# A change to a kernel

A Trainium2 kernel in raw Bass. Each change is traced through the code before it is run; then its result is given, and at the end why.

## The inputs

From the reference program:

~~~python
D_MODEL = 1024
BATCH = 1
SEQ = 256
DEPTH = 1
CHUNK = 64
EPS = 1e-6
GLA_HEADS = 4
GLA_DK = 128
GLA_DV = 128
GLA_LOWRANK = 16
GLA_TAU = 16.0
GLA_QK = GLA_HEADS * GLA_DK
GLA_V = GLA_HEADS * GLA_DV
SGU_GROUPS = 4
SGU_GROUP_DIM = 128
SGU_BLOCK = 128
SGU_W = SGU_GROUPS * SGU_GROUP_DIM
PEER_HEADS = 8
PEER_DKEY = 256
PEER_NKEYS = 128
PEER_TOPK = 16
PEER_EXPERTS = PEER_NKEYS * PEER_NKEYS
PEER_TOKEN_BLOCK = 128
IN_COLS = (GLA_QK, GLA_QK, GLA_V, GLA_V, GLA_LOWRANK, SGU_W, SGU_W, D_MODEL, D_MODEL)
IN_WIDTH = sum(IN_COLS)
ATTN_HEADS = 8
ATTN_QK_DIM = 32
ATTN_V_DIM = 2 * ATTN_QK_DIM
ATTN_WIDTH = ATTN_HEADS * ATTN_V_DIM
Q_BLOCK = 128
SSM_HEADS = 16
SSM_HEAD_DIM = 64
SSM_WIDTH = SSM_HEADS * SSM_HEAD_DIM
SSM_GROUPS = 2
SSM_HEADS_PER_GROUP = SSM_HEADS // SSM_GROUPS
SSM_STATE = 128
CONV_WIDTH = 4
CHUNK_2 = 128
MIX_WIDTH = ATTN_WIDTH + SSM_WIDTH
D_FF = 2816
Q_COLS = ATTN_HEADS * 2 * ATTN_QK_DIM
K_COLS = ATTN_HEADS * 2 * ATTN_QK_DIM
def setup_inputs(seed=0):
    out = dict(first_inputs(seed))
    for name, value in second_inputs(seed + 1).items():
        if name != "x":
            out[name + "_2"] = value
    return out
def setup_inputs(seed=0):
    import zlib
    import numpy as np
    out = dict(_drawn_inputs(seed))
    spreads = {}
    factors = {'gla_norm_g': 7.925,
     'sgu_ln_g': 11.824,
     'sgu_ln_b': 11.82,
     'sgu_b': 8.311,
     'lambda_q1_2': 8.0,
     'lambda_k1_2': 6.248,
     'lambda_k2_2': 45.925,
     'attn_subln_g_2': 3.068,
     'conv_b_2': 3.429,
     'ffn2_post_g_2': 3.571,
     'norm2_g': 2.829}
    for name, (base, spread) in spreads.items():
        noise = np.random.default_rng([zlib.crc32(name.encode()), seed]).standard_normal(out[name].shape)
        drawn = base * np.exp(spread * noise) if base else spread * noise
        out[name] = __import__('jax').numpy.asarray(drawn.astype(out[name].dtype))
    for name, factor in factors.items():
        out[name] = (out[name] * factor).astype(out[name].dtype)
    return out
~~~

## The kernel

This version passes the check below. Parts that the changes do not touch are left out, as marked.

~~~python
import math
from contextlib import ExitStack
import concourse.bass as bass
from concourse import mybir
P = 128
T, D = 256, 1024
NT, NK = T // P, D // P
RING = 3
PART = 1024
ITEM = 2 * PART
NBUF = 3
EPS = 1e-6
# ... lines 13 to 15 left out
SPARSE = 96
# ... lines 17 to 31 left out
SSM_H, SSM_G, SSM_P = 16, 2, 64
XC = 12
CONVW = 4
# ... lines 35 to 49 left out
S_MIX = S_FFA + 3 * NF
S_XB, S_AQ, S_AK, S_AV, S_ZZ = (S_MIX + 4 * n for n in (0, 3, 4, 5, 6))
# ... lines 52 to 64 left out
def _part(main=None, other=None):
    global _parts, _counted
    if main is None and other is None:
# ... lines 68 to 132 left out
_use(("cum", "act"), *[(f"ss{i}", "act") for i in range(4)], ("cb", "dve"))
_by_feature("ak0", "ak1", "dve", "dve")
_use(*[(f"ss{i}", "act") for i in range(4, 8)])
for _r in range(4):
    _use(*[(f"at{i}", "dve") for i in range(4 * _r, 4 * _r + 4)])
# ... lines 138 to 151 left out
MAIN_AT = {name: i for i, (name, _) in enumerate(MAIN)}
# ... lines 153 to 179 left out
for _name, _k in TSTAGES:
    for _j in range(_k):
        _i = T_AT[_name] + _j
        if _name in FOUR_BANKS:
            T_BANK.append((6, 7, 4, 5)[(_j + 2 * (_name == "yb")) % 4])
        elif _name == "ffa":
            T_BANK.append(_j)
        elif _name == "ext":
            T_BANK.append((4, 5, 0, 1)[_j])
        else:
            T_BANK.append(SSM_BANKS[_j] if _name == "ssm" else 6 + _i % 2)
STREAMS = {"n1": (0, "norm1"), "ya": (0, "gla"), "yb": (4, None), "mg": (0, None), "n2": (0, "norm2"),
           "ffa": (0, "ffa"), "mix": (0, "mix"), "att": (0, "subln"), "ssm": (0, "ssm"), "ffb": (0, "ffb")}
STREAM_AT, _n = {}, 0
for _name, _k in TSTAGES:
    if _name in STREAMS:
        STREAM_AT[_name] = _n
        _n += _k
def reader_of(stage, j):
    return {"pt": 1, "ext": 0}.get(stage, (T_AT[stage] + j) % 2)
def reads_upto(i, who):
    return sum(1 for _, e in MAIN[:i + 1] if e == who)
def program(nc, x, panels1, experts, peer_u, peer_v, ffa, panels2, ffb, cols, conv_cols, w_low, w_gate_up, w_sgu, k12,
            w_dt, row_ln, row_post, row_small, row_lam, out):
    f32 = mybir.dt.float32
    u32 = mybir.dt.uint32
    ALU = mybir.AluOpType
    ACT = mybir.ActivationFunctionType
    AX = mybir.AxisListType.X
    f32r = mybir.dt.float32r
    bf16 = mybir.dt.bfloat16
    ctx = ExitStack()
    with ctx:
        def sb(name, shape, dt=f32):
            return ctx.enter_context(nc.sbuf_tensor(name, shape, dt))
        def sem(name):
            return ctx.enter_context(nc.semaphore(name))
        raw = sb("raw", [P, RING, ITEM])
        weights_at = nc.sbuf_base
        whi = sb("whi", [P, NBUF, PART], f32r)
# ... lines 220 to 226 stand in the diff
        xt_plain = nc.alloc_sbuf_tensor_at("xt_plain", [P, 2 * NK * T], f32, offset=xt_at)
        XTh, XTl = XT[:, :, 0, :], XT[:, :, 1, :]
        HAh, HAl = sb("HAh", [P, 2, T], f32r), sb("HAl", [P, 2, T], f32r)
        sel = sb("sel", [P, 3, T])
        i1T, i2T, gT = sel[:, 0], sel[:, 1], sel[:, 2]
        ident = sb("ident", [P, P])
        C = sb("C", [P, NCOLS + 2])
        small = sb("small", [P, 24])
        nst = small[:, 0:20].rearrange("p (a n) -> p a n", a=2)
        warm = [small[:, 20 + n:21 + n] for n in range(4)] + [C[:, NCOLS:NCOLS + 1]]
        eps = C[:, NCOLS + 1:NCOLS + 2]
        ps = ctx.enter_context(nc.psum_tensor("ps", [P, 8, 512], f32))
        hst = arena[:, P * T - 64:].rearrange("p (a b n) -> p a b n", a=2, b=2)
        def col(name, k=0):
            a, n = COLS[name]
            k = k % n if n == 1 else k
            assert k < n
            return C[:, a + k:a + k + 1]
        class Cut:
            def __init__(self, at=0):
                self.at = at
            def __call__(self, *dims):
                n = math.prod(dims)
                v = arena[:, self.at:self.at + n]
                self.at += n
                assert self.at <= P * T - 64, self.at
                if len(dims) == 2:
                    v = v.rearrange("p (a b) -> p a b", a=dims[0])
                if len(dims) == 3:
                    v = v.rearrange("p (a b c) -> p a b c", a=dims[0], b=dims[1])
                return v
        QP_AT = 2 * D
        CONST_AT = 28096
        TAIL_AT = 29440
        WORK_AT = P * TD
        cut = Cut()
        XN = cut(NT, D)
        Kk, V, R, SU, SV = (cut(NT, 512) for _ in range(5))
        GA, GB = cut(NT, D), cut(NT, D)
        L, ZA, O, OSQ = (cut(NT, 512) for _ in range(4))
# ... lines 267 to 271 left out
        cut = Cut(QP_AT)
        QP = cut(16, T)
        cut = Cut(CONST_AT)
# ... lines 275 to 281 left out
        assert cut.at <= TAIL_AT
        G = Cut()(P, TD)
        cut = Cut(WORK_AT)
        XF = cut(NK, TD)
        XROWS = Cut(cut.at)(3, D)
# ... lines 287 to 290 left out
        IOTA = cut(P)
        PST = cut(NT, PEER_H)
        assert cut.at <= CONST_AT
        SEL = Cut(WORK_AT + NK * TD + D + 2 * 16 * P)(SPARSE)
        OT = Cut(WORK_AT + NK * TD + 3 * D)(NK, T)
        cut = Cut(CONST_AT)
        IDF, GS = cut(16, TOPK), cut(NT, P)
        IA, IB = cut(P), cut(P)
        CIA = cut(P).bitcast(u32)
        assert cut.at <= CONST_AT + P + 512 + T
        cut = Cut(TAIL_AT)
        BEST = cut(NT, P)
        CI = cut(NT, P).bitcast(u32)
        CAND = cut(2, 256)
        I1S, I2S = cut(NT, P), cut(NT, P)
        HS, AS = cut(PICKS), cut(PICKS)
        ROWS = cut(PICKS).bitcast(u32)
        GATES = Cut(TAIL_AT)(PICKS)
        DG = Cut(cut.at)(NT, P)
        PICK = cut(TOPK * P // 2).bitcast(bf16).rearrange("p (j n) -> p j n", j=TOPK)
        cut = Cut()
        XN2 = cut(NT, D)
        XRAW = cut(XC, T + CONVW - 1)
        XBC = cut(XC, T)
        Z = cut(NT, D)
        AQ, AK = cut(4, T), cut(4, T)
        AV = cut(NT, 512)
        XS, XD = cut(NT, D), cut(NT, D)
        PR = cut(4, 4, 384)
        AOUT = cut(NT, 512)
        YOFF = cut(D)
        BM = cut(2, P)
        CB = cut(4, P)
        MLE, MGT = cut(P), cut(P)
        DB = cut(384)
        WD = cut(NK, SSM_H)
        DT, DU, AD = cut(NT, SSM_H), cut(NT, SSM_H), cut(NT, SSM_H)
        ECUM = cut(3, SSM_H)
        SMALL = cut(3, SSM_H)
        LAM = cut(4, AT_D)
        LS = cut(8)
# ... lines 332 to 344 stand in the diff
        ASQ = prf[:, 3072:4096].rearrange("p (t n) -> p t n", t=NT)
        SSQ = Z
        HID, HAf = sel[:, 0:2], sel[:, 2]
        RSB, RSB2 = YOFF[:, 0:T], prf[:, 0:T]
        SQUARES = [Z, Cut(at_aout - 13312)(NT, D)]
        FG = XBC.rearrange("p c t -> p (c t)")[:, 0:D]
        ONE1 = [xt_plain[:, PART * b:PART * b + PART].rearrange("p (j c) -> p j c", j=ONES) for b in range(2)]
        ONE2 = xt_plain[:, ITEM:2 * ITEM].rearrange("p (b j c) -> p b j c", b=2, j=ONES)
        GATHERED = [t[:, b, :] for t in (hi_plain, lo_plain) for b in range(NBUF)]
        slot_ready = [sem(f"slot_ready{s}") for s in range(RING)]
        part_hi, part_lo, part_used = sem("part_hi"), sem("part_lo"), sem("part_used")
        xt_hi, xt_lo = sem("xt_hi"), sem("xt_lo")
        x_in = [sem(f"x_in{tt}") for tt in range(NT)]
        cols_in, low_in, consts_in, rows_in = sem("cols_in"), sem("low_in"), sem("consts_in"), sem("rows_in")
        final_in, post_in, mix_in, out_done = sem("final_in"), sem("post_in"), sem("mix_in"), sem("out_done")
        pool_const, pool_const2 = sem("pool_const"), sem("pool_const2")
        dve_step, act_step, dve_hidden = sem("dve_step"), sem("act_step"), sem("dve_hidden")
        main_done = sem("main_done")
        main_read = {"act": sem("main_read_act"), "dve": sem("main_read_dve")}
        t_done = sem("t_done")
        t_read = [sem("t_read_0"), sem("t_read_1")]
        norm_sq, norm_ms, norm_sd, norm_out = sem("norm_sq"), sem("norm_ms"), sem("norm_sd"), sem("norm_out")
        x_new, x_half, x_piece = sem("x_new"), sem("x_half"), sem("x_piece")
        yf_ready, rs_ready, rs_spread = sem("yf_ready"), sem("rs_ready"), sem("rs_spread")
        gla_abs, gla_ln, gla_l, gla_e = sem("gla_abs"), sem("gla_ln"), sem("gla_l"), sem("gla_e")
        gla_kd, gla_state = sem("gla_kd"), sem("gla_state")
        head_ms, head_sd = sem("head_ms"), sem("head_sd")
        ya_ready, vn_ready, yb_ready, merged, masked = (sem("ya_ready"), sem("vn_ready"), sem("yb_ready"),
                                                        sem("merged"), sem("masked"))
        top_shift, top_exp, sel_ready = sem("top_shift"), sem("top_exp"), sem("sel_ready")
        xf_ready, row_in, rows_ready = sem("xf_ready"), sem("row_in"), sem("rows_ready")
        xrow_ready, xrows_ready, sel_made = sem("xrow_ready"), sem("xrows_ready"), sem("sel_made")
        row_here = [sem(f"row_here{s}") for s in range(BUFS)]
        row_used, row_gelu, dots_done = sem("row_used"), sem("row_gelu"), sem("dots_done")
        turned_first, turned_second, tails_moved = sem("turned_first"), sem("turned_second"), sem("tails_moved")
        hot_ready, one_ready, one_scaled = sem("hot_ready"), sem("one_ready"), sem("one_scaled")
        beside_ones, beside_done = sem("beside_ones"), sem("beside_done")
        gate_mm, gate_out, gate_mul = sem("gate_mm"), sem("gate_out"), sem("gate_mul")
        gate_sum = sem("gate_sum")
        h_done, gelu_done, a_used = sem("h_done"), sem("gelu_done"), sem("a_used")
        small_split = sem("small_split")
        gu_done, silu_done, fa_ready, fa_used = sem("gu_done"), sem("silu_done"), sem("fa_ready"), sem("fa_used")
        fa_first = sem("fa_first")
        dt_abs, dt_ln, ad_ready = sem("dt_abs"), sem("dt_ln"), sem("ad_ready")
# ... lines 389 to 391 left out
        ta_ready, xd_ready, xds_ready, att_sq = sem("ta_ready"), sem("xd_ready"), sem("xds_ready"), sem("att_sq")
        w_ready, ssm_gated, ssm_sq, ssm_y = sem("w_ready"), sem("ssm_gated"), sem("ssm_sq"), sem("ssm_y")
        def bank(name):
            return ps[:, MAIN_BANK[MAIN_AT[name]]]
        def claim(pe, name):
            i = before_in(MAIN_BANK, MAIN_AT[name])
            if i is not None:
# ... lines 399 to 409 left out
        def t_claim(pe, stage, j):
            i = before_in(T_BANK, T_AT[stage] + j)
            if i is not None:
# ... lines 413 to 455 left out
        def rest_part(eng, p):
            eng.wait_ge(part_hi, p + 1)
            eng.tensor_tensor(low_weights(p), half(item_of(p), p % 2), whi[:, buf(p), :].bitcast(f32),
                              ALU.subtract).then_inc(part_lo, 1)
        block = ctx.enter_context(nc.Block())
        @block.sync
        def _(sp):
# ... lines 463 to 477 left out
            def load(item, src):
                before = before_in(ITEM_SLOT, item)
                if before is not None:
# ... lines 481 to 497 left out
            sp.dma_start(FG, row_post[0:1, :].broadcast_to([P, D])).then_inc(final_in, 16)
# ... lines 499 to 507 left out
        def _(pool):
# ... lines 509 to 518 left out
            pool.affine_select(out=MDEC, in_=MDEC, compare_op=ALU.is_gt, fill=0.0, base=0,
                               pattern=[[-1, P]], channel_multiplier=1).then_inc(pool_const, 1)
            pool.wait_ge(pool_const, 8)
            pool.affine_select(out=MDEC[:, 0:CH], in_=MDEC[:, 0:CH], compare_op=ALU.is_ge, fill=0.0, base=CH - 1,
                               pattern=[[0, CH]], channel_multiplier=-1).then_inc(pool_const, 1)
            pool.affine_select(out=C2[:, 0:1], in_=C2[:, 0:1], compare_op=ALU.is_ge, fill=0.0, base=CH - 1,
                               pattern=[[0, 1]], channel_multiplier=-1).then_inc(pool_const, 1)
            pool.affine_select(out=C2[:, 1:2], in_=C2[:, 1:2], compare_op=ALU.is_ge, fill=0.0, base=-CH,
                               pattern=[[0, 1]], channel_multiplier=1).then_inc(pool_const, 1)
            pool.wait_ge(rows_in, 16 * 3)
            for g in range(4):
                pool.affine_select(out=WS[:, g, 0:CH], in_=WS[:, g, 0:CH], compare_op=ALU.is_ge, fill=0.0,
                                   base=CH - 1, pattern=[[0, CH]], channel_multiplier=-1).then_inc(masked, 1)
            pool.wait_ge(merged, 4)
            pool.wait_ge(part_lo, S_WQ + 2)
            for p in range(S_WQ + 2, S_EXP):
                rest_part(pool, p)
            pool.wait_ge(main_done, MAIN_AT["sc7"] + 1)
            pool.memset(G[:, FIRST:FIRST + BESIDE, :], 1.0).then_inc(beside_ones, 1)
            pool.wait_ge(rows_ready, 1)
            for n in range(2 * PICKS):
                if n >= BUFS:
                    pool.wait_ge(row_used, n - BUFS + 1)
                pool.indirect_dma_start(
                    out=GATHERED[n % BUFS], out_offset=None, in_=(peer_u, peer_v)[n // PICKS][:, :],
                    in_offset=bass.IndirectOffsetOnAxis(ap=ROWS[:, n % PICKS:n % PICKS + 1], axis=0))\
                    .then_inc(row_here[n % BUFS], 16)
            pool.wait_ge(x_new, 2)
            pool.memset(MLE, 1.0).then_inc(pool_const2, 1)
            pool.memset(MGT, 1.0).then_inc(pool_const2, 1)
            pool.memset(XRAW[:, :, 0:CONVW - 1], 0.0).then_inc(pool_const2, 1)
            pool.iota(DB[:, 0:P], pattern=[[1, P]], base=0, channel_multiplier=-1,
                      allow_small_or_imprecise_dtypes=True).then_inc(pool_const2, 1)
            pool.iota(DB[:, P:384], pattern=[[1, T]], base=-P, channel_multiplier=-1,
                      allow_small_or_imprecise_dtypes=True).then_inc(pool_const2, 1)
            pool.wait_ge(pool_const2, 5)
            pool.affine_select(out=MLE, in_=MLE, compare_op=ALU.is_ge, fill=0.0, base=0,
                               pattern=[[1, P]], channel_multiplier=-1).then_inc(pool_const2, 1)
            pool.affine_select(out=MGT, in_=MGT, compare_op=ALU.is_gt, fill=0.0, base=0,
                               pattern=[[-1, P]], channel_multiplier=1).then_inc(pool_const2, 1)
            pool.affine_select(out=DB[:, 0:P], in_=DB[:, 0:P], compare_op=ALU.is_ge, fill=-1e32, base=0,
# ... lines 560 to 565 stand in the diff
                for _ in range(n):
                    pe.matmul(out[:, 0:P], ident[:, :], ident[:, :], start=True, stop=True)
            def transposes(stage, srcs, norm=None, waits=None, pieces=None, scales=None, pairs=None, keep={}):
                for j in pairs or range((len(srcs) + 3) // 4):
                    t_claim(pe, stage, j)
                    keep_busy(t_bank(stage, j), keep.get(j, 0))
                    if waits is not None:
                        pe.wait_ge(*waits(j))
                    four = list(enumerate(srcs[4 * j:4 * j + 4]))
                    for n, (q, s) in enumerate(four[0::2] + four[1::2]):
                        if norm is not None and j == 0 and n in (0, 2):
                            pe.wait_ge(norm_out, 2 * norm + n // 2 + 1)
                        if pieces is not None and j % 2 == 0 and n in (0, 2):
                            pieces(j + n // 2)
                        if scales is None:
                            last = pe.transpose(t_bank(stage, j)[:, P * q:P * q + P], s, ident[:, :])
                        else:
                            last = pe.matmul(t_bank(stage, j)[:, P * q:P * q + P], s, scales[:, q % 2, :], start=True,
                                             stop=True)
                    last.then_inc(t_done, 1)
            def tile_transposes(stage, src, arrive, scales=None, order=range(NT), keep={}):
                pairs = dict(TSTAGES)[stage]
                for j in range(pairs):
                    t_claim(pe, stage, j)
                for tt in order:
                    for j in range(pairs):
                        keep_busy(t_bank(stage, pairs - 1 if (tt, j) == (1, 2) else 0)[:, P:2 * P], keep.get((tt, j), 0))
                        arrive(tt, j // 2)
                        for q in range(2):
                            c = slice(P * (2 * q + tt), P * (2 * q + tt) + P)
                            k = 2 * j + q
                            if scales is None:
                                last = pe.transpose(t_bank(stage, j)[:, c], src[:, tt, P * k:P * k + P], ident[:, :])
                            else:
                                last = pe.matmul(t_bank(stage, j)[:, c], src[:, tt, P * k:P * k + P], scales[:, tt, :],
                                                 start=True, stop=True)
                        if tt == order[-1]:
                            last.then_inc(t_done, 1)
            def tiles(src, n):
                return [src[:, tt, P * k:P * k + P] for k in range(n) for tt in range(NT)]
            def products(out, stationary, moving, w_moving, start, stop):
                (xh, xl, x3), (wh, wl) = (stationary, moving) if w_moving else (moving, stationary)
                for n, (w, x) in enumerate(((wh, xh), (wh, xl), (wl, x3))):
# ... lines 609 to 665 left out
            def wide_panel(names, p, chunks, start=True, order=range(4), claims=False, ends=True, acts=stream_acts):
                for n, k in enumerate(chunks):
# ... lines 668 to 707 left out
            def spread_scales(i, out):
                for tt in range(NT):
                    last = pe.matmul(out[:, P * tt:P * tt + P], nst[:, i % 2, 8 + tt:9 + tt].broadcast_to([P, P]),
# ... lines 711 to 757 left out
            for tt in range(NT):
                for j, name in enumerate((f"oe{tt}", f"oo{tt}")):
# ... lines 760 to 866 left out
            for c in range(P):
# ... lines 868 to 870 left out
                for k in range(NK):
                    at = T * (k % 2) + SPARSE
                    last = pe.matmul(t_bank("ffa", k // 2)[:, at:at + TD], w[:, P * k:P * k + P], G[:, c, :], start=False,
# ... lines 874 to 896 left out
            def feed_forward(s0, base, outs, between=None):
# ... lines 898 to 901 left out
                def gate_up(f, p, lo, b, wait_bank=True, spread=False, between=None):
# ... lines 903 to 912 left out
                    if between is not None:
# ... lines 914 to 956 left out
            turn_back(1)
            keep_busy(ps[:, 6], 2)
            new_stream("ffa")
            feed_forward(S_FFA, 0, [f"fa{i}" for i in range(4)], between=lambda: (turn_back(2), turn_back(3)))
            tile_transposes("mix", X, lambda tt, hf: pe.wait_ge(x_piece, 2 * tt + hf + 1), keep=PIECES)
            new_stream("mix")
            pe.wait_ge(small_split, 2)
            claim(pe, "dt")
            keep_busy(bank("dt"), 5)
            for k in range(NK):
                chunk_in(k)
                c = slice(SSM_H * k, SSM_H * k + P)
                last = products(bank("dt")[:, 0:T], (HAh[:, 0, c], HAl[:, 0, c]),
                                (XTh[:, k], XTl[:, k], XTh[:, k]), False, k == 0, k == NK - 1)
            last.then_inc(main_done, 1)
            claim(pe, "xb0")
            claim(pe, "xb2")
            for c in range(2):
                pe.wait_ge(part_lo, S_XB + c + 1)
                u_part(bank("xb0")[:, T * c:T * c + T], S_XB + c).then_inc(main_done if c else part_used, 1)
                if c == 0:
                    pe.wait_ge(rs_ready, 3)
                    spread_scales(1, bank("xb2"))
            read_out(pe, "dt")
            t_claim(pe, "dtt", 0)
            for tt in range(NT):
                last = pe.transpose(t_bank("dtt", 0)[:, SSM_H * tt:SSM_H * tt + SSM_H],
                                    DTT[0:SSM_H, P * tt:P * tt + P], ident[0:SSM_H, 0:SSM_H])
            last.then_inc(t_done, 1)
            for j in range(1, 6):
                by_feature([f"xb{j}"], S_XB + 2 * j)
            by_feature(["aq0", "aq1"], S_AQ)
            transposes("xs", [XBC[:, k, P * tt:P * tt + P] for k in range(8) for tt in range(NT)],
                       waits=lambda j: (conv_silu, j + 1))
            pe.wait_ge(conv_silu, 5)
            transposes("bm", [XBC[:, 8 + g, 0:P] for g in range(2)])
            pe.wait_ge(ad_ready, 1)
            pe.wait_ge(pool_const2, 9)
            claim(pe, "cum")
            for n, (m, c) in enumerate(((MLE, 0), (MLE, 1), (MGT, 0))):
# ... lines 997 to 1008 stand in the diff
            claim(pe, "cb")
            for c in range(2):
                for g in range(2):
                    last = pe.matmul(bank("cb")[:, P * (2 * c + g):P * (2 * c + g) + P],
                                     XBC[:, 8 + g, P * c:P * c + P], XBC[:, 10 + g, P * c:P * c + P], start=True,
                                     stop=True)
            last.then_inc(main_done, 1)
            by_feature(["ak0", "ak1"], S_AK)
            between_tokens(1)
            read_out(pe, "ak1")
            for i in range(16):
                r, g = i // 4, i % 4
                claim(pe, f"at{i}")
                rows = slice(AT_D * g, AT_D * g + AT_D)
                pe.matmul(bank(f"at{i}")[:, 0:P], AQ[rows, r, 0:P], AK[rows, r, 0:P], start=True, stop=True)
                pe.matmul(bank(f"at{i}")[:, P:384], AQ[rows, r, P:T], AK[rows, r, :], start=True,
                          stop=True).then_inc(main_done, 1)
                if g == 3:
                    token_part(["av0", "av1"], S_AV, r)
            def within_tokens(c):
                pe.wait_ge(w_ready, 2 * c + 2)
                pe.wait_ge(xd_ready, c + 1)
                for g in range(2):
                    name = f"yd{2 * c + g}"
                    claim(pe, name)
                    for j in range(8):
                        h = 8 * g + j
                        last = pe.matmul(bank(name)[:, SSM_P * j:SSM_P * j + SSM_P], W[c][:, h, :],
                                         XD[:, c, SSM_P * h:SSM_P * h + SSM_P], start=True, stop=True)
                    last.then_inc(main_done, 1)
            by_token(["zz0", "zz1"], S_ZZ)
            within_tokens(0)
            pe.wait_ge(xds_ready, 1)
            for g in range(2):
                claim(pe, f"st{g}")
                pe.matmul(bank(f"st{g}"), BM[:, g, :], XDS[:, 512 * g:512 * g + 512], start=True,
                          stop=True).then_inc(main_done, 1)
            read_out(pe, "av1")
            probabilities = [PR[:, h // 2, 2 * (h % 2), P * j:P * j + P] for h in range(AT_H) for j in range(3)]
            normalised = lambda j: (att_a, (4 * j + 3) // 6 + 1)
# ... lines 1049 to 1082 left out
        def _(act):
            steps = [0]
            parts = [0]
            def split_to(p):
                for q in range(parts[0], p + 1):
                    round_part(act, q)
                parts[0] = max(parts[0], p + 1)
# ... lines 1090 to 1103 left out
            def link(ins):
                steps[0] += 1
                ins.then_inc(act_step, 1)
                act.wait_ge(act_step, steps[0])
# ... lines 1108 to 1112 left out
            def norm_squares(i, parts, arrive=None):
                squares = (XN if i == 0 else SQUARES[i % 2]).rearrange("p t d -> p (t d)")
                for n, part in enumerate(parts):
                    if arrive:
                        arrive[n]()
                    w = part.shape[-1]
                    act.activation(squares[:, w * n:w * n + w], part, ACT.Square,
# ... lines 1120 to 1134 left out
            def tile_stats(i, parts, arrive):
                squares = SQUARES[i % 2].rearrange("p t d -> p (t d)")
                for n, part in enumerate(parts):
                    arrive[n]()
                    act.activation(squares[:, 512 * n:512 * n + 512], part, ACT.Square,
# ... lines 1140 to 1148 left out
            def turned(stage, pairs, dst, gain=None):
                for j in t_mine(1, stage, pairs):
                    turned_pair(stage, j)
                    for q in range(2):
                        k = 2 * j + q
                        last = act.activation(dst[:, k, :], t_bank(stage, j)[:, T * q:T * q + T], ACT.Copy,
                                              scale=1.0 if gain is None else gain(k))
# ... lines 1156 to 1174 left out
            act.dma_start(LNG, row_ln[0:1, :].broadcast_to([P, 512])).then_inc(rows_in, 16)
            act.dma_start(LNB, row_ln[1:2, :].broadcast_to([P, 512])).then_inc(rows_in, 16)
# ... lines 1177 to 1226 left out
            act.dma_start(XROWS[:, 0, :], row_post[4:5, :].broadcast_to([P, D])).then_inc(row_in, 16)
# ... lines 1228 to 1314 left out
            def mixing_loads():
                act.dma_start(PG, row_post[1:2, :].broadcast_to([P, D])).then_inc(post_in, 16)
                act.dma_start(WD, w_dt).then_inc(mix_in, 16)
                act.dma_start(CONV, conv_cols).then_inc(mix_in, 16)
                act.dma_start(SMALL, row_small.rearrange("(o a) n -> o a n", o=1).broadcast_to([P, 3, SSM_H]))\
                   .then_inc(mix_in, 16)
                act.dma_start(LAM, row_lam.rearrange("(o a) n -> o a n", o=1).broadcast_to([P, 4, AT_D]))\
                   .then_inc(mix_in, 16)
            def feed_forward(s0, base):
# ... lines 1324 to 1332 left out
                if base:
                    act.dma_start(PG, row_post[3:4, :].broadcast_to([P, D])).then_inc(post_in, 16)
# ... lines 1335 to 1371 left out
            act.dma_start(PG, row_post[2:3, :].broadcast_to([P, D])).then_inc(post_in, 16)
            def conv_first(j):
                split_to(S_XB + 2 * j + 4)
                read_out(act, f"xb{j}")
                for c in range(2 * j, 2 * j + 2):
                    last = act.activation(XBC[:, c, :], XRAW[:, c, CONVW - 1:], ACT.Identity,
                                          scale=CONV[:, c, CONVW - 1:CONVW], bias=CONV[:, c, CONVW:CONVW + 1])
# ... lines 1379 to 1399 left out
            split_to(S_AQ + 3)
# ... lines 1401 to 1407 left out
            read_done(act.activation(ECUM, b[:, 0:3 * SSM_H].rearrange("p (a h) -> p a h", a=3), ACT.Exp))
            def decays(c):
                for q in range(4):
                    b = take(f"ss{4 * c + q}")
# ... lines 1412 to 1418 left out
            for r in range(4):
                split_to(S_AV + r + 2 + max(r - 1, 0))
                act.wait_ge(att_max, r + 1)
                for i in range(4 * r, 4 * r + 4):
                    g = i % 4
                    for tt, seg in enumerate((slice(0, P), slice(P, 384))):
# ... lines 1425 to 1478 left out
        def _(dve):
            steps = [0]
            parts = [0]
            def split_to(p):
                for q in range(parts[0], p + 1):
                    if not pooled(q):
                        rest_part(dve, q)
                parts[0] = max(parts[0], p + 1)
# ... lines 1487 to 1500 left out
            def link(ins):
                steps[0] += 1
                ins.then_inc(dve_step, 1)
                dve.wait_ge(dve_step, steps[0])
# ... lines 1505 to 1555 left out
            def turned(stage, pairs, dst, gain=None):
                for j in t_mine(0, stage, pairs):
                    turned_pair(stage, j)
                    for q in range(2):
                        k = 2 * j + q
                        src = t_bank(stage, j)[:, T * q:T * q + T]
                        if gain is None:
# ... lines 1563 to 1566 left out
            def stream_lo(stage, pairs=None):
                c0, gain = STREAMS[stage]
                for j in pairs or range(dict(TSTAGES)[stage]):
                    turned_pair(stage, j)
                    dve.wait_ge(xt_hi, STREAM_AT[stage] + j + 1)
                    for q in range(2):
# ... lines 1573 to 1576 left out
                        last = dve.scalar_tensor_tensor(lo, t_bank(stage, j)[:, T * q:T * q + T],
                                                        col(gain, k) if gain else 1.0, hi.bitcast(f32), ALU.mult,
                                                        ALU.subtract)
                    last.then_inc(xt_lo, 1)
            def small_parts(src, n):
                w = src.rearrange("p k c -> p (k c)").unsqueeze(1).broadcast_to([P, n, P])
                hi, lo = (part[:, 0, 0:P * n].rearrange("p (a c) -> p a c", a=n) for part in (HAh, HAl))
                link(dve.tensor_copy(hi, w))
                dve.tensor_tensor(lo, w, hi.bitcast(f32), ALU.subtract).then_inc(small_split, 1)
# ... lines 1586 to 1598 left out
            for j in range(2):
                b = take(f"q{j}")
                read_done(dve.scalar_tensor_tensor(QT[:, 2 * j:2 * j + 2, :], b.rearrange("p (c t) -> p c t", c=2),
                                                   float(P) ** -0.5, RSB1.unsqueeze(1).broadcast_to([P, 2, T]),
# ... lines 1603 to 1609 left out
            for name, dst in (("k", Kk), ("v", V)):
                for tt in range(NT):
                    if name == "k" and tt == 0:
                        split_to(6)
                        dve.wait_ge(gla_ln, 1)
                        dve.tensor_tensor(L, L, ZA, ALU.subtract).then_inc(gla_l, 1)
# ... lines 1616 to 1633 left out
            for tt in range(NT):
                for j, name in enumerate((f"oe{tt}", f"oo{tt}")):
# ... lines 1636 to 1649 left out
            for tt in range(NT):
                ins = dve.tensor_scalar(SV[:, tt, :], SV[:, tt, :], MV[:, tt, 0:1], rs[:, tt:tt + 1], ALU.subtract,
# ... lines 1652 to 1654 left out
            link(dve.tensor_tensor(SV, SV, LNG.unsqueeze(1).broadcast_to([P, NT, 512]), ALU.mult))
            dve.tensor_tensor(SV, SV, LNB.unsqueeze(1).broadcast_to([P, NT, 512]), ALU.add).then_inc(vn_ready, 1)
# ... lines 1657 to 1664 left out
            link(dve.tensor_tensor(o8, o8, rs.unsqueeze(2).broadcast_to([P, 8, P]), ALU.mult))
# ... lines 1666 to 1767 left out
            def top_heads(i, tt):
# ... lines 1769 to 1772 left out
                for n, h in enumerate(heads):
                    ins = dve.tensor_tensor(CAND[:, n, :].rearrange("p (a b) -> p a b", a=TOPK),
                                            VAL[:, tt, 2 * h, :].unsqueeze(2).broadcast_to(sq),
                                            VAL[:, tt, 2 * h + 1, :].unsqueeze(1).broadcast_to(sq), ALU.add)
# ... lines 1777 to 1780 left out
            def picks(tt):
# ... lines 1782 to 1787 left out
                for side, (rank, dst) in enumerate(((IA, I1S), (IB, I2S))):
                    rank = rank.rearrange("p (h k) -> p h k", h=PEER_H)
                    idf = IDF.rearrange("p (h s) k -> p h s k", s=2)[:, :, side, :]
                    for j in range(TOPK):
                        ins = dve.scalar_tensor_tensor(PICK[:, j, :].rearrange("p (n k) -> p n k", k=TOPK), rank, float(j),
                                                       idf[:, :, j:j + 1].broadcast_to(ranks3), ALU.is_equal, ALU.mult)
# ... lines 1794 to 1802 left out
            for m in range(3):
                part = slice(32 * m, 32 * m + 32)
                ins = dve.scalar_tensor_tensor(ROWS[SPARSE:P, part], first[part, SPARSE:P], float(NKEYS), second[part, SPARSE:P],
# ... lines 1806 to 1812 left out
            dve.tensor_tensor(gs, best, best[:, :, 0:1].broadcast_to([P, NT * PEER_H, TOPK]), ALU.subtract)\
# ... lines 1814 to 1820 left out
            dve.tensor_tensor(gs, gs, pst.unsqueeze(2).broadcast_to([P, NT * PEER_H, TOPK]), ALU.mult)\
# ... lines 1822 to 1825 left out
            for m in range(3):
                part = slice(32 * m, 32 * m + 32)
                dve.tensor_copy(GATES[SPARSE:P, part], gates[part, SPARSE:P])
# ... lines 1829 to 1842 left out
            def hots(out, idx, g, n):
                shape = [P, n, P]
                t = SPARSE + g * ONES
                return dve.tensor_tensor(out, IOTA.unsqueeze(1).broadcast_to(shape),
                                         idx[:, t:t + n].unsqueeze(2).broadcast_to(shape), ALU.is_equal)
# ... lines 1848 to 1907 left out
            def feed_forward(s0, base):
# ... lines 1909 to 1932 left out
                def up_parts(f, b, wait_used=True, copied=5):
# ... lines 1934 to 1938 left out
                    dve.tensor_tensor(HAl[:, b, :], HAf, HAh[:, b, :].bitcast(f32), ALU.subtract)\
# ... lines 1940 to 1946 left out
                def last_times_up(f, b):
# ... lines 1948 to 1954 left out
                    dve.tensor_tensor(HAl[:, b, first], HAf[:, first], HAh[:, b, first].bitcast(f32), ALU.subtract)\
# ... lines 1956 to 1958 left out
                    dve.tensor_tensor(HAl[:, b, second], HAf[:, second], HAh[:, b, second].bitcast(f32), ALU.subtract)\
# ... lines 1960 to 1976 left out
                if not base:
                    for tt, done in enumerate((x_half, x_new)):
# ... lines 1979 to 1984 left out
                with dve.Fori(1, NF // 2 - 2, 1) as i:
                    for s in range(2):
                        f, p = i * 2 + s, s0 + 2 + 3 * s
                        for j in range(3):
                            q = p + j
                            dve.wait_ge(part_hi, f * 3 + (s0 + 3 + j))
                            dve.tensor_tensor(wlo[:, buf(q), :], half(item_of(q), q % 2),
                                              whi[:, buf(q), :].bitcast(f32), ALU.subtract).then_inc(part_lo, 1)
# ... lines 1993 to 2025 left out
            norm_root(5)
            dve.sem_inc(rs_ready, 1)
            split_to(S_XB + 2)
            dve.wait_ge(rs_spread, 3)
            link(dve.tensor_copy(RSB2, bank("xb2")[:, 0:T]))
            dve.wait_ge(mix_in, 16 * 4)
            b = take("dt")
            read_done(dve.tensor_tensor(DTT[0:SSM_H, :], b[0:SSM_H, 0:T], RSB2[0:SSM_H, :], ALU.mult))
            turned_pair("dtt", 0)
            link(dve.tensor_tensor(DT, t_bank("dtt", 0)[:, 0:2 * SSM_H].rearrange("p (t h) -> p t h", t=NT),
                                   SMALL[:, 0, :].unsqueeze(1).broadcast_to([P, NT, SSM_H]), ALU.add))
            dve.sem_inc(t_read[T_AT["dtt"] % 2], 1)
            dve.scalar_tensor_tensor(DU, DT, -1.0, DT, ALU.mult, ALU.max).then_inc(dt_abs, 1)
            link(dve.tensor_scalar(DT, DT, 0.0, None, ALU.max))
            lam = LAM.rearrange("p (a b) n -> p a b n", a=2)
            link(dve.tensor_tensor(lam[:, :, 0, :], lam[:, :, 0, :], lam[:, :, 1, :], ALU.mult))
            dve.tensor_reduce(LS[:, 0:2], lam[:, :, 0, :], AX, ALU.add).then_inc(lam_sum, 1)
            two = RSB2.unsqueeze(1).broadcast_to([P, 2, T])
            def conv_rows(j):
                b = take(f"xb{j}")
                read_done(dve.tensor_tensor(XRAW[:, 2 * j:2 * j + 2, CONVW - 1:], b.rearrange("p (c t) -> p c t", c=2),
                                            two, ALU.mult))
                split_to(S_XB + 2 * j + 4)
            def conv(j):
                read_out(dve, f"xb{j}")
                dve.wait_ge(conv_begun, j + 1)
                for w in range(CONVW - 1):
                    for c in range(2 * j, 2 * j + 2):
                        ins = dve.scalar_tensor_tensor(XBC[:, c, :], XRAW[:, c, w:w + T], CONV[:, c, w:w + 1],
                                                       XBC[:, c, :], ALU.mult, ALU.add)
                    if w < CONVW - 2:
                        link(ins)
                ins.then_inc(conv_out, 1)
            dve.wait_ge(pool_const2, 9)
            conv_rows(0)
            conv(0)
            split_to(S_XB + 5)
            conv_rows(1)
            conv(1)
            split_to(S_XB + 7)
            dve.wait_ge(dt_ln, 1)
# ... lines 2067 to 2073 stand in the diff
            for j in range(2, 6):
# ... lines 2075 to 2084 stand in the diff
                    read_done(dve.scalar_tensor_tensor(dst[:, 2 * j:2 * j + 2, :], b.rearrange("p (c t) -> p c t", c=2),
                                                       scale, two, ALU.mult, ALU.mult))
            def weights(c):
                after(f"ss{4 * c + 3}")
                for g in range(2):
                    w = W[c][:, 8 * g:8 * g + 8, :]
                    dve.tensor_tensor(w, w, CB[:, 2 * c + g, :].unsqueeze(1).broadcast_to([P, 8, P]), ALU.mult)\
                       .then_inc(w_ready, 1)
            def by_head(t):
                return t.rearrange("p (h n) -> p h n", h=SSM_H)
            def over_head(t):
                return t.unsqueeze(2).broadcast_to([P, SSM_H, SSM_P])
            heads("aq", AQ, float(AT_D) ** -0.5)
            after("cum")
            for c in range(2):
                dve.tensor_tensor(by_head(XD[:, c, :]), by_head(XS[:, c, :]), over_head(DT[:, c, :]), ALU.mult)\
                   .then_inc(xd_ready, 1)
            dve.wait_ge(pool_const2, 9)
            b = take("cb")
            read_done(dve.tensor_tensor(CB, b.rearrange("p (a l) -> p a l", a=4),
                                        MLE.unsqueeze(1).broadcast_to([P, 4, P]), ALU.mult))
            after("cb")
            weights(0)
            for c in range(2):
                ins = dve.tensor_tensor(by_head(XSKIP[:, c, :]), by_head(XS[:, c, :]), over_head(SMALL[:, 2, :]), ALU.mult)
                if c == 0:
                    split_to(S_AK + 2)
            link(ins)
            heads("ak", AK, 1.0)
            pr = PR.rearrange("p r g n -> p (r g) n")
            split_to(S_AV + 1)
            for r in range(4):
                for i in range(4 * r, 4 * r + 4):
                    g = i % 4
                    h = 2 * r + g // 2
                    dve.wait_ge(main_done, MAIN_AT[f"at{i}"] + 1)
                    b = bank(f"at{i}")
                    read_done(dve.scalar_tensor_tensor(PR[:, r, g, :], DB, 2.0 ** (-8.0 * (h + 1) / AT_H), b[:, 0:384],
                                                       ALU.mult, ALU.add))
                if r == 3:
                    split_to(S_AV + 5)
                read_out(dve, f"at{4 * r + 3}")
# ... lines 2127 to 2130 left out
            def normalise(r):
# ... lines 2132 to 2137 left out
                for i in (4 * r + 1, 4 * r + 3):
                    for tt, seg in enumerate(segs):
# ... lines 2140 to 2142 left out
                for i in (4 * r, 4 * r + 2):
                    for tt, seg in enumerate(segs):
# ... lines 2145 to 2161 left out
            for g in range(2):
                b = arrived(dve, f"yo{g}")
                e = ECUM[:, 1, 8 * g:8 * g + 8].unsqueeze(2).broadcast_to([P, 8, SSM_P])
# ... lines 2165 to 2177 left out
            for tt in range(NT):
                b = take(f"ao{tt}")
                ins = dve.tensor_tensor(AOUT[:, tt, :].rearrange("p (h v) -> p h v", h=AT_H),
                                        b.rearrange("p (h v) -> p h v", h=AT_H),
                                        rs[:, 8 * tt:8 * tt + 8].unsqueeze(2).broadcast_to([P, AT_H, AT_V]), ALU.mult)
# ... lines 2183 to 2208 left out
def kernel(**inputs):
# ... lines 2210 to 2233 left out
    def ffn(n):
# ... lines 2235 to 2237 left out
        steps = np.concatenate([gu[1:-3], down[:-4]], axis=1).reshape(-1, P, PART)
        return items(np.concatenate([gu[0], steps, gu[-3:].reshape(-1, P, PART), down[-4:, 0]]))
# ... lines 2240 to 2248 left out
    conv_cols = np.concatenate([a["conv_w_2"][0].reshape(CONVW, XC, P).transpose(2, 1, 0),
                                a["conv_b_2"][0].reshape(XC, P).T[:, :, None]], axis=2)
    arrays = {
# ... lines 2252 to 2258 left out
        "w_dt": w2[:, 4096:4112].reshape(NK, P, SSM_H).transpose(1, 0, 2),
# ... lines 2260 to 2273 left out
~~~

## The check

Each version is built for the chip and then run in the instruction-level simulator with its race detector on. The run must end, and the outputs must be finite and agree with the reference within bounds. A version can fail by a data race, a semaphore race, a deadlock, NaN or inf, wrong values, a read of memory that it has not written, or a refusal by the build. The simulator fills memory that was never written with NaN and refuses most reads of bytes that still belong to an earlier tile.

## Change 1, to the kernel above

~~~diff
--- before.py
+++ after.py
@@ -220,7 +220,10 @@
         wlo = sb("wlo", [P, NBUF, PART], f32r)
         hi_plain = nc.alloc_sbuf_tensor_at("hi_plain", [P, NBUF, PART], f32, offset=weights_at)
         lo_plain = nc.alloc_sbuf_tensor_at("lo_plain", [P, NBUF, PART], f32, offset=weights_at + 4 * NBUF * PART)
+        arena_at = nc.sbuf_base
         arena = sb("arena", [P, P * T])
+        ROUND_AT = 8224
+        arena_r = nc.alloc_sbuf_tensor_at("arena_r", [P, P * T - ROUND_AT], f32r, offset=arena_at + 4 * ROUND_AT)
         X = sb("X", [P, NT, D])
         xt_at = nc.sbuf_base
         XT = sb("XT", [P, NK, 2, T], f32r)
@@ -332,13 +335,25 @@
         AMAX, ASUM = cut(16, 2), cut(16, 2)
         PG = cut(D)
         SSTATE = cut(2, 512)
+        at_ta0 = cut.at
         TA0 = cut(SSM_H, P)
         CONV = cut(XC, CONVW + 1)
         DTT = cut(T)
+        ADL = cut(NT, SSM_H)
+        def rounded(n, at=None):
+            at = cut.at if at is None else at
+            cut.at = max(cut.at, at + n)
+            return arena_r[:, at - ROUND_AT:at - ROUND_AT + n]
+        adh = rounded(NT * SSM_H)
+        ADH = adh.bitcast(f32).rearrange("p (t h) -> p t h", t=NT)
+        after_gt = rounded(P)
         prf = PR.rearrange("p a b c -> p (a b c)")
         AT = Cut(2048)(24, P)
         at_aout = 2048 + XC * (T + CONVW - 1) + XC * T + 2048 + 2048 + 1024 + 4096 + 6144
-        TA = [TA0, Cut(at_aout)(SSM_H, P)]
+        at_z = 2048 + XC * (T + CONVW - 1) + XC * T
+        at_pr = at_aout - 6144
+        TA = [[rounded(SSM_H * P, at) for at in ats]
+              for ats in ((at_ta0, at_z), (at_aout, at_pr + 3072))]
         W = [XN2.rearrange("p a b -> p (a b)").rearrange("p (h s) -> p h s", h=SSM_H), TA0]
         XDS = Cut(2048)(D)
         XSKIP = XBC[:, 0:8, :].rearrange("p c t -> p (c t)").rearrange("p (a d) -> p a d", a=NT)
@@ -560,6 +575,15 @@
                                pattern=[[-1, P]], channel_multiplier=1).then_inc(pool_const2, 1)
             pool.affine_select(out=DB[:, P:384], in_=DB[:, P:384], compare_op=ALU.is_ge, fill=-1e32, base=P,
                                pattern=[[-1, T]], channel_multiplier=1).then_inc(pool_const2, 1)
+            pool.wait_ge(pool_const2, 9)
+            pool.tensor_copy(after_gt, MGT).then_inc(pool_const2, 1)
+            pool.wait_ge(ad_ready, 1)
+            for c in range(2):
+                for part, steps in zip(TA[c], (ADH, ADL)):
+                    pool.tensor_tensor(part.rearrange("p (h l) -> p h l", h=SSM_H),
+                                       MLE.unsqueeze(1).broadcast_to([P, SSM_H, P]),
+                                       steps[:, c, :].unsqueeze(2).broadcast_to([P, SSM_H, P]), ALU.mult)\
+                        .then_inc(ta_ready, 1)
         @block.tensor
         def _(pe):
             def keep_busy(out, n):
@@ -997,12 +1021,13 @@
                 last = pe.matmul(bank("cum")[:, SSM_H * n:SSM_H * n + SSM_H], m, AD[:, c, :], start=True, stop=True)
             last.then_inc(main_done, 1)
             def between_tokens(c):
-                pe.wait_ge(ta_ready, c + 1)
+                pe.wait_ge(pool_const2, 10)
+                pe.wait_ge(ta_ready, 2 * c + 2)
                 for q in range(4):
                     claim(pe, f"ss{4 * c + q}")
-                    for j in range(4):
-                        last = pe.matmul(bank(f"ss{4 * c + q}")[:, P * j:P * j + P], TA[c][:, 4 * q + j, :], MLE,
-                                         start=True, stop=True)
+                    for n, part in enumerate(TA[c]):
+                        last = pe.matmul(bank(f"ss{4 * c + q}"), after_gt, part[:, 512 * q:512 * q + 512],
+                                         start=n == 0, stop=n == 1)
                     last.then_inc(main_done, 1)
             between_tokens(0)
             pe.wait_ge(conv_silu, 6)
@@ -2067,7 +2092,9 @@
             link(dve.tensor_tensor(DT, DT, DU, ALU.add))
             ins = dve.scalar_tensor_tensor(AD, DT, -1.0, SMALL[:, 1, :].unsqueeze(1).broadcast_to([P, NT, SSM_H]),
                                            ALU.mult, ALU.mult)
-            ins.then_inc(ad_ready, 1)
+            link(ins)
+            link(dve.tensor_copy(adh, AD.rearrange("p t h -> p (t h)")))
+            dve.tensor_tensor(ADL, AD, ADH, ALU.subtract).then_inc(ad_ready, 1)
             dve.wait_ge(lam_exp, 1)
             link(dve.tensor_tensor(LS[:, 4:5], LS[:, 3:4], LS[:, 2:3], ALU.subtract))
             link(dve.tensor_scalar(LS[:, 5:6], LS[:, 4:5], -LAMBDA_INIT, None, ALU.add))
@@ -2075,10 +2102,7 @@
                 conv_rows(j)
                 conv(j)
                 split_to(S_XB + 2 * j + 5)
-            for c in range(2):
-                split_to(S_AQ + 2 + c)
-                dve.tensor_tensor(TA[c], MGT.unsqueeze(1).broadcast_to([P, SSM_H, P]),
-                                  AD[:, c, :].unsqueeze(2).broadcast_to([P, SSM_H, P]), ALU.mult).then_inc(ta_ready, 1)
+            split_to(S_AQ + 3)
             def heads(name, dst, scale):
                 for j in range(2):
                     b = take(f"{name}{j}")
~~~

### Trace

1. The diff, hunk by hunk.
 - Allocation: `arena_r`, an f32r name for the arena from element 8224.
 - Cuts: `ADL`, `adh`/`ADH`, `after_gt`. `TA[c]` becomes a pair of 2048-element f32r pieces at `(at_ta0, at_z)` and `(at_aout, at_pr + 3072)`.
 - Pool: copies `MGT` to `after_gt` (`pool_const2` 10), waits `ad_ready`, writes four pieces (`ta_ready` 1..4).
 - PE: `between_tokens` waits 10 and `2 * c + 2`, with two 512-column matmuls per `ss` bank.
 - DVE at `AD`: adds `adh` and `ADL` before `ad_ready`.
 - DVE: the `TA` loop is dropped and `split_to(S_AQ + 3)` kept.

2. Does `arena_r` name the right bytes? `arena_at = nc.sbuf_base` is taken just before `arena`, as `weights_at` is before `whi`. Element `at` of the arena is element `at - 8224` of `arena_r`, whose byte offset is `4 * 8224`. Its size of 32768 - 8224 = 24544 ends at the arena's end. The lowest use is `at_z` = 2048 + 3108 + 3072 = 8228, at index 4. No new space is taken.

3. Cut positions.
 - XN2 0, XRAW 2048, XBC 5156, Z 8228, AQ 10276, AK 11300, AV 12324, XS 13348, XD 15396, PR 17444, AOUT 23588.
 - YOFF 24612, BM 25636, CB 25892, MLE 26404, MGT 26532, DB 26660, WD 27044, DT/DU/AD 27172, ECUM 27268, SMALL 27316, LAM 27364, LS 27492.
 - AMAX/ASUM 27500, PG 27564, SSTATE 28588, TA0 29612, CONV 31660, DTT 31720, ADL 31976, adh 32008, after_gt 32040 to 32168.
 - `rounded` carries no assertion, but 32168 is below the `hst` start of 32704.
 - The formulas give `at_aout` = 23588 and `at_pr` = 17444, both matching the cuts.

4. The pieces are TA[0] = [29612, 31660) and [8228, 10276), and TA[1] = [23588, 25636) and [20516, 22564). The first is TA0, the second exactly Z, the third exactly AOUT plus YOFF, ending where BM starts. The fourth lies inside PR. `rounded` with an explicit `at` leaves `cut.at` at its maximum, so nothing moves.

5. Can pool overwrite live data in Z? `SQUARES[0]` is Z, for even norms. Pool writes only after `ad_ready`, which DVE raises after `norm_root(5)`, `rs_spread`, the dt product and `dt_ln`. Those follow the mix transposes, hence the end of the first feed-forward and norm 4. Norm 5 uses `Cut(23588 - 13312)` = 10276, which is AQ/AK, right after Z. XBC, being written by conv, ends at 8228. The adjacent ranges touch without overlap.

6. Can Z be rewritten before PE has read it? The next writer consumes `zz0`/`zz1`, which PE issues by `by_token` after both `between_tokens` calls and the at loop. The Trainium skill's TensorE page states that matmuls start and complete in program order, so the `zz` increment implies that the ss reads ended. The evacuation lines are left out, but they have nothing to copy earlier.

7. PR: `RSB2` is prf 0:256, live through conv and `heads`. The piece at prf 3072:5120 avoids it. DVE's first write there is `PR[:, 2, 0]` at 2 * 1536 = 3072, after `main_done` for at8, which is behind ss7 on PE. `PR[:, 0]` and `PR[:, 1]` end at 3072. `ASQ` at 3072:4096 belongs to later attention output. This range stays clear.

8. AOUT/YOFF: `RSB` in YOFF serves the feed-forwards. The first ended before `x_piece` and thus before `ad_ready`; the second comes later. TA[1] used these bytes before, but written later by DVE. In the new interval, conv uses XRAW, XBC, CONV and RSB2, and the transposes fill XS and BM. None lies in 23588 to 25636.

9. TA0 is also `W[1]`. ACT's decay for c = 1 writes W[1] after taking `ss4`, behind ss3 on PE. PE's second round reads TA[1], not TA0, so the alias closes.

10. `after_gt`, `adh` and `ADL` lie in the old tail region (BEST, CAND, PICK from 29440). Pool copies only after `x_new` reached 2 and `pool_const2` 9; DVE's own writes come much later. PICK belongs to the expert selection that precedes x_new's second increment. The feed-forward's visible scratch (`sel`, YOFF, HAh) does not reach 32040.

11. `pool_const2`: three memsets and two iotas give 5, then MLE, MGT and two DB selects give 9. The tenth increment is gated by `pool.wait_ge(pool_const2, 9)`, so waits for 9 on PE and DVE mean the same nine. That wait also covers the page's warning about Q7 cores running ahead. PE waits 10 before reading `after_gt`.

12. DVE chain: AD is written and `link(ins)` waits; `adh` is written and linked; `ADL = AD - ADH` carries `ad_ready`. Pool reads ADH and ADL after it, and PE's cum reads AD after it. Later DVE instructions do not write any of the three. Each same-engine read-after-write has its semaphore.

13. `ta_ready`: for c = 0 pool increments to 2 and PE waits 2; for c = 1 it reaches 4 and PE waits 4. Both pieces are then complete. Pool now needs only `ad_ready`, which DVE raises before conv of panels 2 to 5, so no cycle forms. The retained `split_to(S_AQ + 3)` covers both former splits, S_AQ+2 and S_AQ+3, before `heads`; the removed writes carried no other wait.

14. Arithmetic. Formerly out[m, l] = sum over k of MGT[k,m] AD[k,h] MLE[k,l], with MGT * AD stationary. Now `after_gt` [k, m] is stationary and MLE[k,l] * AD[k,h] moves, giving the same sum. For q = 0 columns 0:512 are heads 0 to 3; for q = 3, 1536:2048 are heads 12 to 15, matching `P * j` in a bank. Piece 0 has start True, stop False; piece 1 False, True. A 512-wide fp32 output fills exactly one bank, and the second matmul adds on set bits.

15. Precision: masks are 0 or 1, exact in f32r. The hi piece is already rounded, so multiplying keeps it; only the lo piece is still to be rounded, at most a second-order error, as in the weight split.

16. Legality: pool touches only SBUF. An f32r output from pool already occurs in `rest_part`; copying to an f32r tile occurs on DVE in `small_parts`. Both matmul operands are f32r, and each comes from an f32r-typed write. Shapes [P, 16, 128] agree among out, MLE broadcast and steps broadcast.

17. Weighing: no fault stands. The riskiest access is pool's early write of the lo pieces into Z and PR; `pool.wait_ge(ad_ready, 1)` orders it behind old users, and in-order PE completion before at8 and zz orders later users. Residual doubt lies in omitted evacuation lines and the builder's view of the aliased f32r name. The forecast is a pass.

Verdict before the run: it passes the check (chance of passing: 82 in 100).

### Result

The version passed the check. It also gave the right result on a Trainium2 chip.

## Why change 1 passed

A near version read memory that it had not written, or went out of bounds:

~~~text
RuntimeError: Attempt to read data for sbuf tensor arena (id: 11) accessed memory that's potentially conflicting with
  - arena_r_51 (line 226, 
~~~

From that version to this one:

~~~diff
--- before.py
+++ after.py
@@ -340,10 +340,11 @@
         CONV = cut(XC, CONVW + 1)
         DTT = cut(T)
-        ADH, ADL = cut(NT, SSM_H), cut(NT, SSM_H)
+        ADL = cut(NT, SSM_H)
         def rounded(n, at=None):
             at = cut.at if at is None else at
             cut.at = max(cut.at, at + n)
             return arena_r[:, at - ROUND_AT:at - ROUND_AT + n]
-        adh = rounded(NT * SSM_H, cut.at - 2 * NT * SSM_H)
+        adh = rounded(NT * SSM_H)
+        ADH = adh.bitcast(f32).rearrange("p (t h) -> p t h", t=NT)
         after_gt = rounded(P)
         prf = PR.rearrange("p a b c -> p (a b c)")
~~~

The easiest place to break was the high part of AD, because `arena_r` and `arena` name the same bytes. DVE writes it with `dve.tensor_copy(adh, ...)`, through `arena_r`. It is then read as `ADH` by `dve.tensor_tensor(ADL, AD, ADH, ALU.subtract)` and by the pool loop over `(ADH, ADL)`.

`ADH = adh.bitcast(f32).rearrange(...)` keeps those reads on the name that wrote the bytes. In the near version `ADH` was cut from `arena`, while `adh` was `rounded(..., cut.at - 2 * NT * SSM_H)`. That is 64 elements back, exactly on `ADH`, elements 31976 to 32008. Its message refuses a read through `arena` that conflicts with `arena_r`. The pair is likely DVE's subtract reading `ADH` after the copy to `adh`, since the message is cut off. The rule is inferred from the message and from the repair that passed: most reads under one tensor name of bytes last written under an overlapping name are refused.

The other pieces fit it: pool writes `after_gt` and `TA[c]` and PE reads them, all through `arena_r`. `ADL` is written and read through `arena`. The order is held by `link`, `ad_ready`, `pool_const2` at 10 and `ta_ready` at 2 and 4.

The trace in hindsight. The forecast was right. The cuts recount: Z at 8228, PR at 17444, AOUT at 23588, the end at 32168; so do `pool_const2` at 9 and 10 and `ta_ready` at 4.

Step 12 covers the deciding instructions but closes only their order; it never asks under which name `ADH` is read, the point on which the near version failed. Step 17 leaves "the builder's view of the aliased f32r name" as doubt, and the pass settles that for the simulator. Steps 6, 9 and 10 rest partly on left-out lines (who consumes `zz0`/`zz1`, the decay writes, the feed-forward scratch); the pass shows no refusal there.

To carry over. When a change lays a second tensor of another dtype over part of an existing one, list for each value the name that writes it and the name that reads it; most reads under the old name of bytes last written under the new one are refused by this simulator, even with a semaphore in between.
